# A change to a kernel

A Trainium2 kernel in Tile for eight cores. Each change is traced through the code before it is run; then its result is given, and at the end why.

## The inputs

From the reference program:

~~~python
D_MODEL = 1024
BATCH = 1
SEQ = 1024
DEPTH = 1
N_META = 16
EPS = 1e-6
MLA_HEADS = 8
Q_LORA_RANK = 384
KV_LORA_RANK = 256
QK_NOPE_DIM = 128
QK_ROPE_DIM = 64
V_HEAD_DIM = 128
MLA_WIDTH = MLA_HEADS * V_HEAD_DIM
ROPE_THETA = 10000.0
Q_BLOCK = 128
HGRN_KEY_DIM = 128
HGRN_HEADS = D_MODEL // HGRN_KEY_DIM
HGRN_VAL_DIM = D_MODEL // HGRN_HEADS
HGRN_K_WIDTH = HGRN_HEADS * HGRN_KEY_DIM
HGRN_V_WIDTH = HGRN_HEADS * HGRN_VAL_DIM
CHUNK = 64
SUB_CHUNK = 16
N_SUB = CHUNK // SUB_CHUNK
HGRN_PAD = CHUNK - N_META
D_FF = -(-8 * D_MODEL // (3 * 256)) * 256
IN_SIZES = [Q_LORA_RANK, KV_LORA_RANK, QK_ROPE_DIM,
            HGRN_K_WIDTH, HGRN_K_WIDTH, HGRN_K_WIDTH, HGRN_V_WIDTH, HGRN_V_WIDTH,
            D_MODEL, D_MODEL]
IN_WIDTH = int(sum(IN_SIZES))
IN_SPLIT = [int(v) for v in np.cumsum(IN_SIZES)[:-1]]
kernel_name = "hybrid_mla_hgrn2_gated_encoder"
_drawn_inputs = setup_float32
def setup_float32(seed: int = 0) -> dict:
    key = jax.random.key(0)
    ks = jax.random.split(key, 20)
    f32 = jnp.float32
    nrm = lambda k, shape, fan_in: jax.random.normal(k, shape, f32) * fan_in ** -0.5
    gain = lambda k, shape: 1.0 + 0.02 * jax.random.normal(k, shape, f32)
    return {
        "x": jax.random.normal(ks[0], (BATCH, SEQ, D_MODEL), f32),
        "meta_tokens": jax.random.normal(ks[1], (N_META, D_MODEL), f32),
        "g_mix_pre": gain(ks[2], (DEPTH, D_MODEL)),
        "w_in": nrm(ks[3], (DEPTH, D_MODEL, IN_WIDTH), D_MODEL),
        "g_cq": gain(ks[4], (DEPTH, Q_LORA_RANK)),
        "g_ckv": gain(ks[5], (DEPTH, KV_LORA_RANK)),
        "w_uq": nrm(ks[6], (DEPTH, Q_LORA_RANK, MLA_HEADS * (QK_NOPE_DIM + QK_ROPE_DIM)), Q_LORA_RANK),
        "w_ukv": nrm(ks[7], (DEPTH, KV_LORA_RANK, MLA_HEADS * (QK_NOPE_DIM + V_HEAD_DIM)), KV_LORA_RANK),
        "lb_logits": 0.1 * jax.random.normal(ks[8], (DEPTH + 1, 2, HGRN_K_WIDTH), f32),
        "g_hgrn": gain(ks[9], (DEPTH, HGRN_VAL_DIM)),
        "w_o": nrm(ks[10], (DEPTH, D_MODEL, D_MODEL), D_MODEL),
        "g_mix_post": gain(ks[11], (DEPTH, D_MODEL)),
        "g_ffn_pre": gain(ks[12], (DEPTH, D_MODEL)),
        "w_gate": nrm(ks[13], (DEPTH, D_MODEL, D_FF), D_MODEL),
        "w_up": nrm(ks[14], (DEPTH, D_MODEL, D_FF), D_MODEL),
        "w_down": nrm(ks[15], (DEPTH, D_FF, D_MODEL), D_FF),
        "g_ffn_post": gain(ks[16], (DEPTH, D_MODEL)),
    }
def setup_float32(seed=0):
    import zlib
    import numpy as np
    out = dict(_drawn_inputs(seed))
    spreads = {}
    factors = {'meta_tokens': 2.798,
     'g_cq': 8.0,
     'g_ckv': 8.0,
     'lb_logits': 22.475,
     'g_hgrn': 25.128,
     'g_mix_post': 3.428,
     'g_ffn_pre': 3.474,
     'g_ffn_post': 17.473}
    for name, (base, spread) in spreads.items():
        noise = np.random.default_rng([zlib.crc32(name.encode()), seed]).standard_normal(out[name].shape)
        drawn = base * np.exp(spread * noise) if base else spread * noise
        out[name] = __import__('jax').numpy.asarray(drawn.astype(out[name].dtype))
    for name, factor in factors.items():
        out[name] = (out[name] * factor).astype(out[name].dtype)
    return out
def setup_inputs():
    return {k: jnp.asarray(v).astype(jnp.bfloat16) for k, v in setup_float32(0).items()}
~~~

## The kernel

This version passes the check below. Parts that the changes do not touch are left out, as marked.

~~~python
import numpy as np
import concourse.bass as bass
from concourse import mybir
from concourse.kernels.custom_comms.mesh import (
    tile_mesh_allgather_device,
    tile_mesh_alltoall_device,
)
from concourse.libnrt import (
    PhysicalAddress,
    get_dma_mask_from_physical,
    logical_to_physical_core_id,
)
BF = mybir.dt.bfloat16
F32 = mybir.dt.float32
U8 = mybir.dt.uint8
HF = mybir.dt.float16
AF = mybir.ActivationFunctionType
OP = mybir.AluOpType
AX = mybir.AxisListType
GROUPS = [list(range(8))]
L, T, M = 1040, 1024, 16
D = 1024
DFF = 2816
EPS = 1e-6
NJ = 8
SCALE = 192.0 ** -0.5
ALL = ("core_a", "core_b", "hbm")
def input_shard_spec():
    return {"w_uq": (None, None, ALL), "w_ukv": (None, None, ALL), "lb_logits": (None, None, ALL)}
def _tables():
    inv = 10000.0 ** (-np.arange(0, 64, 2, dtype=np.float32) / 64)
    ang = np.arange(L, dtype=np.float32)[:, None] * inv[None, :].astype(np.float32)
    cos, sin = np.cos(ang).T, np.sin(ang).T
    return np.concatenate([cos, cos, -sin, sin], axis=0).astype(np.float32)
def _bytes(shape, dt):
    n = int(np.prod(shape[1:])) * {BF: 2, HF: 2, F32: 4, U8: 1}[dt]
    return (n + 31) // 32 * 32
class Region:
    def __init__(self, pool, base, limit, name):
        self.pool, self.off, self.end, self.name = pool, base, base + limit, name
    def __call__(self, name, shape, dt):
        n = _bytes(shape, dt)
        assert self.off + n <= self.end, (self.name, name, self.off + n - self.end)
        t = self.pool.tile(list(shape), dt, name=name, tag=name, offset=self.off)
        self.off += n
        return t
def kernel(tc, ins, outs):
    nc = tc.nc
    V, S, G, PE, SY = nc.vector, nc.scalar, nc.gpsimd, nc.tensor, nc.sync
    pid = nc.partition_id()
    x = ins["x"][0]
    w_in = ins["w_in"][0]
    out = outs[0]
    rope_t = nc.inline_tensor(_tables(), name="rope_tab")
    import ml_dtypes
    bf = ml_dtypes.bfloat16
    ident_d = nc.inline_tensor(np.eye(128, dtype=bf), name="ident_tab")
    fold = np.zeros((128, 128), dtype=bf)
    fold[np.arange(64), np.arange(64)] = 1
    fold[64 + np.arange(64), np.arange(64)] = 1
    fold_d = nc.inline_tensor(fold, name="fold_tab")
    sidx, tidx = np.arange(128)[:, None], np.arange(128)[None, :]
    same = (sidx // 32) == (tidx // 32)
    mf = np.tile((same & (sidx <= tidx)).astype(np.uint8), (1, 4))
    mb = np.tile((same & (sidx >= tidx)).astype(np.uint8), (1, 4))
    mask_d = nc.inline_tensor(np.concatenate([mf, mb], axis=1), name="mask_tab")
    with tc.sbuf_pool(name="ar", bufs=1) as pool, tc.psum_pool(name="ps", bufs=1) as psp:
        E0, E_N = 0, 63488
        H0, H_N = E0 + E_N, 53000 // 32 * 32
        R0, R_N = H0 + H_N, 45056
        C0 = R0 + R_N
        RE = Region(pool, E0, E_N, "E")
        RH = Region(pool, H0, H_N, "H")
        RR = Region(pool, R0, R_N, "R")
        RC = Region(pool, C0, 212800 - C0, "C")
        turn = {"big": 0, "sml": 0}
        def bank(name, shape, dt, b):
            return psp.tile(list(shape), dt, name=name, tag=name, offset=2048 * b)
        def big(name):
            turn["big"] += 1
            return bank(name, [128, 1024], F32, 2 * (turn["big"] % 3))
        def sml(name, shape, dt):
            turn["sml"] += 1
            return bank(name, shape, dt, 6 + turn["sml"] % 2)
        xt = [None] * NJ
        def load_x(eng, j, n):
            t = RE("x%d" % j, [128, n, 1024], BF)
            eng.dma_start(t[:], x[j * 128:(j + n) * 128, :].rearrange("(b p) d -> p b d", p=128))
            for i in range(n):
                xt[j + i] = t[:, i, :]
        ident = RC("ident", [128, 128], BF)
        vecs = RC("vecs", [12, 128], BF)
        mhalf = RC("mhalf", [128, 8], F32)
        V.memset(mhalf[:], -0.5)
        mtry = RC("mtry", [128, 1], F32)
        V.memset(mtry[:], 1.0)
        G.tensor_tensor(mtry[:], mtry[:], mhalf[:, 0:1], OP.pow)
        spn_off = RC.off
        spn = RC("spn", [128, 256], BF)
        V.memset(spn[:], 1.0)
        epsc = RC("epsc", [128, 1], F32)
        V.memset(epsc[:], EPS)
        sqw = RC("sqw", [128, 1], F32)
        phalf = RC("phalf", [128, 1], F32)
        V.memset(phalf[:], 0.5)
        meta_x = RE("meta_x", [128, 1024], BF)
        G.memset(meta_x[:], 0.0)
        load_x(SY, 0, 1)
        S.dma_start(ident[:], ident_d[:, :])
        S.dma_start(vecs[0:8, :], ins["g_mix_pre"][0].rearrange("(k p) -> k p", p=128))
        warm = RC("warm", [128, 1], F32)
        S.activation(warm[:], mhalf[:, 0:1], AF.Sigmoid)
        load_x(SY, 1, 1)
        SY.dma_start(vecs[8:12, :], ins["lb_logits"].rearrange("l d w -> (l d) w"))
        load_x(SY, 2, 2)
        load_x(SY, 4, 2)
        load_x(SY, 6, 2)
        SY.dma_start(meta_x[0:16, :], ins["meta_tokens"][:, :])
        hnT = RE("hnT", [128, 8, L], HF)
        wh = RE("wh", [128, 8, 7 * 128], BF)
        w7 = w_in[:, 704:704 + 7168].rearrange("(k p) (s c) -> p k s c", p=128, s=7)
        wc_off = RE.off - E0
        wc = RE("wc", [128, 8, 768], BF)
        def load_head(s):
            SY.dma_start(wh[:, :, s * 128:(s + 1) * 128], w7[:, :, s, bass.ds(pid * 128, 128)])
        for s in (1, 2, 0):
            load_head(s)
        SY.dma_start(wc[:, :, 0:704], w_in[:, 0:704].rearrange("(k p) c -> p k c", p=128))
        vec2 = RC("vec2", [13, 128], BF)
        SY.dma_start(vec2[0:3, :], ins["g_cq"][0].rearrange("(k p) -> k p", p=128))
        SY.dma_start(vec2[3:5, :], ins["g_ckv"][0].rearrange("(k p) -> k p", p=128))
        SY.dma_start(vec2[5:13, :], ins["g_ffn_pre"][0].rearrange("(k p) -> k p", p=128))
        rk = RR("rk", [128, 144], F32)
        SY.dma_start(rk[:, 0:128], rope_t[:, bass.ds(pid * 128 + M, 128)])
        SY.dma_start(rk[:, 128:144], rope_t[:, 0:16])
        foldT = RC("fold", [128, 128], BF)
        SY.dma_start(foldT[:], fold_d[:, :])
        for s in (3, 4, 5, 6):
            load_head(s)
        wuq = RR("wuq", [128, 3, 256], BF)
        SY.dma_start(wuq[:, :, 0:192], ins["w_uq"][0].rearrange("(k p) c -> p k c", p=128))
        wukv = RR("wukv", [128, 2, 256], BF)
        SY.dma_start(wukv[:], ins["w_ukv"][0].rearrange("(k p) c -> p k c", p=128))
        rq = RR("rq", [128, T], F32)
        SY.dma_start(rq[:], rope_t[:, M:L])
        masks = RC("masks", [128, 1024], U8)
        SY.dma_start(masks[:], mask_d[:, :])
        ghg = RC("ghg", [128, 128], BF)
        SY.dma_start(ghg[:], ins["g_hgrn"][0].partition_broadcast(128))
        wo_off = RC.off
        wo = RC("wo", [128, 8, 1024], BF)
        SY.dma_start(wo[:], ins["w_o"][0].rearrange("(k p) c -> p k c", p=128))
        hown = RC("hown", [128, 1024], BF)
        SY.dma_start(hown[:], x[bass.ds(pid * 128, 128), :])
        gpost = RC("gpost", [128, 1024], BF)
        SY.dma_start(gpost[:], ins["g_mix_post"][0].partition_broadcast(128))
        gpost2 = RC("gpost2", [128, 1024], BF)
        SY.dma_start(gpost2[:], ins["g_ffn_post"][0].partition_broadcast(128))
        wg = [None] * 8
        wgs = ins["w_gate"][0].rearrange("(k p) c -> p k c", p=128)
        def load_wg(k):
            wg[k] = pool.tile([128, DFF], BF, name="wg%d" % k, tag="wg%d" % k, offset=E0 + 2 * DFF * k)
            SY.dma_start(wg[k][:], wgs[:, k, :])
        ones = RC("ones", [128, 128], BF)
        G.memset(ones[:], 1.0)
        rst = RH("rst", [128, T], BF)
        G.memset(rst[:], 1.0)
        G.memset(rst[:].rearrange("p (n c) -> p n c", c=128)[:, :, 0:1], 0.0)
        gT_ps = sml("gT_ps", [128, 12], BF)
        gmix = RC("gmix", [128, 12], F32)
        nosync = mybir.DependencyInfo(mybir.DependencyClass.NoSync, mybir.DependencyReason.DATA)
        def after(b, a):
            tc.add_manual_dep(b.ins, a.ins.name, nosync, reason="order")
            return b
        def rstd(o, i, eps):
            p, n = o.shape[0], o.shape[1]
            V.tensor_scalar(o, i, eps, None, OP.add)
            G.tensor_tensor(o, o, mhalf[0:p, 0:n], OP.pow)
        junk = RH("junk", [128, 1024], BF)
        junkv = pool.tile([128, 1024], BF, name="junkv", tag="junkv", offset=RH.off + 8256)
        ssx = RC("ssx", [128, 9], F32)
        rsx = RC("rsx", [128, 9], F32)
        gmb = gmix[:, 0:8].unsqueeze(2)
        identh = RC("identh", [128, 128], HF)
        V.tensor_copy(identh[:], ident[:])
        dg_off = RC.off
        dg_ = [RC("dg%d" % i, [128, 128], HF) for i in range(3)]
        tiles = [(xt[j], 128, M + 128 * j) for j in range(8)] + [(meta_x[:], 16, 0)]
        tps = {}
        def nsq(idx, eng):
            src = tiles[idx][0]
            if eng is S:
                S.activation(junk[:], src, AF.Square, accum_out=ssx[:, idx:idx + 1])
            else:
                V.scalar_tensor_tensor(junkv[:], src, 1.0, src, OP.mult, OP.mult, accum_out=ssx[:, idx:idx + 1])
            G.tensor_scalar(rsx[:, idx:idx + 1], ssx[:, idx:idx + 1], D * EPS, None, OP.add)
            rs_last[0] = G.tensor_tensor(rsx[:, idx:idx + 1], rsx[:, idx:idx + 1], mhalf[:, 0:1], OP.pow)
        rs_last = [None]
        dum0 = bank("dum0", [128, 512], F32, 6)
        def spin(n):
            for _ in range(n):
                PE.matmul(dum0[:, 0:256], ident[:], spn[:], start=True, stop=True)
        def ntr(idx):
            src, np_, col = tiles[idx]
            dg = dg_[idx % 3]
            V.tensor_scalar(dg[:, 0:np_], identh[:, 0:np_], rsx[:, idx:idx + 1], 32.0, OP.mult, OP.mult)
            turn["big"] += 1
            b = 2 * (turn["big"] % 3)
            tp = [bank("tp%d_%d" % (idx, i), [128, 4, 128], F32, b + i) for i in range(2)]
            for k in range(8):
                PE.matmul(tp[k // 4][:, k % 4, 0:np_], src[:, k * 128:(k + 1) * 128], dg[:, 0:np_], start=True, stop=True)
            tps[idx] = tp
        def nev(idx, ks=7):
            src, np_, col = tiles[idx]
            tp = tps[idx]
            for k in range(ks, 8):
                S.activation(hnT[:, k, col:col + np_], tp[1][:, k - 4, 0:np_], AF.Copy, scale=gmix[:, k:k + 1])
            for i in range(2):
                n = 4 if i == 0 else ks - 4
                V.tensor_tensor(hnT[:, 4 * i:4 * i + n, col:col + np_], tp[i][:, 0:n, 0:np_],
                                gmb[:, 4 * i:4 * i + n, :].broadcast_to([128, n, np_]), OP.mult)
        lbd = RC("lbd", [128, 4], F32)
        lb = RC("lb", [128, 4], F32)
        noml = RC("noml", [128, 2], F32)
        def lb_ops():
            V.tensor_tensor(lbd[:, 0:2], gmix[:, 8:10], gmix[:, 10:12], OP.subtract)
            V.tensor_tensor(lbd[:, 2:4], gmix[:, 10:12], gmix[:, 8:10], OP.subtract)
            S.activation(lb[:], lbd[:], AF.Sigmoid)
        def proj_m():
            pm = big("pm")[:, 0:16]
            for k in range(8):
                PE.matmul(pm, wh[:, k, 128:256], hnT[:, k, 0:M], start=(k == 0), stop=(k == 7))
            return lambda: S.activation(sg[0][:, 0:M], pm, AF.Sigmoid)
        sg_off = [RH.off, RH.off + 4160]
        sg = [RH("sg0", [128, L], F32), RH("sg1", [128, T], F32)]
        b_ = [RH("b0", [128, T], F32), RH("b1", [128, T], F32)]
        bm = RH("bm", [128, 16], F32)
        et_ = [RH("et%d" % i, [128, T], BF) for i in range(3)]
        def late(nm):
            o, shp = {"kq1": (wc_off, [128, T]), "th": (wc_off + 2048, [128, 8, 384]), "g1": (wc_off + 8192, [128, 8, 128])}[nm]
            return pool.tile(shp, BF, name="l_" + nm, tag="l_" + nm, offset=E0 + o)
        kk0_off = RR.off
        kk_ = [RR("k0", [128, L], BF), RR("k1", [128, T], BF)]
        qT = RR("qT", [128, T], BF)
        def proj_f(d, h):
            ps = sml("pf%d%d" % (d, h), [128, 512], F32)
            o = (M if d == 0 else 0) + h * 512
            def part(c):
                t0 = M + h * 512 + c * 256
                for k in range(8):
                    PE.matmul(ps[:, c * 256:(c + 1) * 256], wh[:, k, (1 + d) * 128:(2 + d) * 128], hnT[:, k, t0:t0 + 256],
                              start=(k == 0), stop=(k == 7))
            return part, lambda: S.activation(sg[d][:, o:o + 512], ps[:], AF.Sigmoid)
        ET = mybir.EngineType
        with tc.manual_schedule(engines={ET.PE, ET.Activation, ET.DVE, ET.Pool}):
            nsq(0, S)
            nsq(1, V)
            nsq(2, S)
            spin(10)
            PE.transpose(gT_ps[:], vecs[:, :], ident[0:12, 0:12])
            ntr(0)
            V.tensor_copy(gmix[:], gT_ps[:])
            nsq(3, S)
            ntr(1)
            spin(3)
            nev(0, 8)
            ntr(2)
            spin(3)
            nev(1)
            nsq(4, S)
            ntr(3)
            f00, a00 = proj_f(0, 0)
            f00(0)
            nev(2)
            nsq(5, S)
            ntr(4)
            f10, a10 = proj_f(1, 0)
            f10(0)
            nev(3)
            nsq(6, S)
            ntr(5)
            f00(1)
            nev(4)
            nsq(7, S)
            ntr(6)
            nev(5)
            nsq(8, S)
            a00()
            f10(1)
            ntr(7)
            nev(6, 6)
            a10()
            f01, a01 = proj_f(0, 1)
            f01(0)
            ntr(8)
            nev(7, 6)
            nev(8, 8)
            f11, a11 = proj_f(1, 1)
            f11(0)
            f01(1)
            lb_ops()
            a01()
            proj_m()()
            f11(1)
            sig_last = a11()
            V.tensor_scalar(noml[:], lb[:, 2:4], -1.0, None, OP.mult)
            pow_last = rs_last[0]
        for k in range(3):
            load_wg(k)
        for d in range(2):
            V.tensor_scalar(kk_[d][:], sg[d][:], noml[:, d:d + 1], lb[:, 2 + d:3 + d], OP.mult, OP.add)
        for d in range(2):
            ln_last = after(S.activation(sg[d][:], sg[d][:], AF.Ln, scale=lb[:, 2 + d:3 + d], bias=lb[:, d:d + 1]), sig_last)
        after(G.tensor_copy(wc[:, :, 704:736], wc[:, :, 672:704]), pow_last)
        after(G.tensor_copy(wc[:, :, 736:768], wc[:, :, 640:672]), pow_last)
        after(G.tensor_copy(wuq[:, :, 192:224], wuq[:, :, 160:192]), pow_last)
        after(G.tensor_copy(wuq[:, :, 224:256], wuq[:, :, 128:160]), pow_last)
        g2_ps = sml("g2_ps", [128, 14], BF)
        PE.transpose(g2_ps[:, 0:13], vec2[:, :], ident[0:13, 0:13])
        gc = RC("gc", [128, 5], F32)
        V.tensor_scalar(gc[:, 0:3], g2_ps[:, 0:3], float(384.0 ** 0.5), None, OP.mult)
        V.tensor_scalar(gc[:, 3:5], g2_ps[:, 3:5], 16.0, None, OP.mult)
        gffT = RC("gffT", [128, 8], F32)
        V.tensor_copy(gffT[:], g2_ps[:, 5:13])
        hT = RR("hT", [128, 8, 144], HF)
        V.tensor_copy(hT[:, :, 0:128], hnT[:, :, bass.ds(pid * 128 + M, 128)])
        V.tensor_copy(hT[:, :, 128:144], hnT[:, :, 0:M])
        pc = big("pc")
        pcs = [pc[:, 0:144], pc[:, 144:288], pc[:, 288:432], pc[:, 512:656], pc[:, 656:800], pc[:, 800:944]]
        for c in range(6):
            for k in range(8):
                PE.matmul(pcs[c], wc[:, k, c * 128:(c + 1) * 128], hT[:, k, :], start=(k == 0), stop=(k == 7))
        sqc = RR("sqc", [128, 5, 144], BF)
        S.activation(sqc[:, 0:3, :], pc[:, 0:432].rearrange("p (c t) -> p c t", c=3), AF.Square)
        S.activation(sqc[:, 3:5, :], pc[:, 512:800].rearrange("p (c t) -> p c t", c=2), AF.Square)
        ssc = sml("ssc", [128, 2, 144], F32)
        for c in range(3):
            PE.matmul(ssc[:, 0, :], ones[:], sqc[:, c, :], start=(c == 0), stop=(c == 2))
        for c in range(2):
            PE.matmul(ssc[:, 1, :], ones[:], sqc[:, 3 + c, :], start=(c == 0), stop=(c == 1))
        rsc = RR("rsc", [128, 2, 144], F32)
        lnc = RR("lnc", [128, 2, 144], F32)
        epc = RC("epc", [128, 2], F32)
        G.memset(epc[:, 0:1], 384 * EPS)
        G.memset(epc[:, 1:2], 256 * EPS)
        for i in range(2):
            ln_last = S.activation(lnc[:, i, :], ssc[:, i, :], AF.Ln, bias=epc[:, i:i + 1])
        for i in range(2):
            exp0 = after(S.activation(rsc[:, i, :], lnc[:, i, :], AF.Exp, scale=-0.5), ln_last)
        mine = RR("mine", [128, 6, 128], HF)
        cmz = RC("cmz", [128, 2, 128], HF)
        G.memset(cmz[:], 0.0)
        krT = RC("krT", [128, L], HF)
        for c in range(5):
            r = rsc[:, 0 if c < 3 else 1, :]
            V.scalar_tensor_tensor(mine[:, c, :], pcs[c][:, 0:128], gc[:, c:c + 1], r[:, 0:128], OP.mult, OP.mult)
            if c >= 3:
                V.scalar_tensor_tensor(cmz[:, c - 3, 0:16], pcs[c][:, 128:144], gc[:, c:c + 1], r[:, 128:144], OP.mult, OP.mult)
        rkp = RR("rkp", [128, 144], HF)
        V.tensor_tensor(rkp[:], pcs[5], rk[:], OP.mult)
        pkr = sml("pkr", [128, 144], F32)
        PE.matmul(pkr[:], foldT[:], rkp[:], start=True, stop=True)
        V.tensor_copy(mine[:, 5, :], pkr[:, 0:128])
        V.tensor_copy(krT[:, 0:16], pkr[:, 128:144])
        every = RR("every", [128, 8, 768], HF)
        tile_mesh_allgather_device(tc, every[:], mine[:].rearrange("p c t -> p (c t)"), "R p f -> S p R f", replica_groups=GROUPS)
        pq = big("pq")
        sq_ = late("kq1")
        for h in range(2):
            sl = slice(h * 512, (h + 1) * 512)
            for k in range(8):
                PE.matmul(pq[:, sl], wh[:, k, 0:128], hnT[:, k, M + h * 512:M + (h + 1) * 512], start=(k == 0), stop=(k == 7))
            after(S.activation(sq_[:, sl], pq[:, sl], AF.Tanh, scale=0.5), exp0)
            V.scalar_tensor_tensor(qT[:, sl], sq_[:, sl], 1.0, pq[:, sl], OP.add, OP.mult)
        vT = RR("vT", [128, 8, 128], BF)
        vm = RC("vm", [128, 128], BF)
        th = late("th")
        Gt = RC("Gt", [128, 8, 128], BF)
        tga = RC("tga", [128, 8, 128], BF)
        pvm = sml("pvm", [128, 128], F32)
        for k in range(8):
            PE.matmul(pvm[:], hnT[:, k, 0:128], wh[:, k, 384:512], start=(k == 0), stop=(k == 7))
        V.tensor_copy(vm[:], pvm[:])
        g1 = late("g1")
        def gates(jp):
            ps = big("pg%d" % jp)
            for jj in range(2):
                j = 2 * jp + jj
                p5 = ps[:, jj * 512:(jj + 1) * 512]
                for k in range(8):
                    PE.matmul(p5, hnT[:, k, M + 128 * j:M + 128 * (j + 1)], wh[:, k, 384:896],
                              start=(k == 0), stop=(k == 7))
            p3 = ps[:].rearrange("p (j c) -> p j c", j=2)
            sl = slice(2 * jp, 2 * jp + 2)
            S.activation(vT[:, sl, :], p3[:, :, 0:128], AF.Copy)
            after(S.activation(th[:, sl, :], p3[:, :, 128:512], AF.Tanh, scale=0.5), exp0)
            V.scalar_tensor_tensor(g1[:, sl, :], th[:, sl, 0:128], 1.0, p3[:, :, 128:256], OP.add, OP.mult)
        rst1 = rst[:, :]
        V.tensor_tensor_scan(b_[0][:], rst1, sg[0][:, M:L], 0.0, OP.mult, OP.add)
        V.tensor_tensor_scan(b_[1][:, ::-1], rst1, sg[1][:, ::-1], 0.0, OP.mult, OP.add)
        V.tensor_tensor_scan(bm[:], ones[:, 0:16], sg[0][:, 0:M], 0.0, OP.mult, OP.add)
        dm = RH("dm", [128, 16], F32)
        V.tensor_scalar(dm[:], bm[:], -1.0, bm[:, 15:16], OP.mult, OP.add)
        em = RH("em", [128, 16], BF)
        after(S.activation(em[:], dm[:], AF.Exp), exp0)
        ksm = RC("ksm", [128, 128], BF)
        G.memset(ksm[:], 0.0)
        V.tensor_tensor(ksm[:, 0:M], em[:], kk_[0][:, 0:M], OP.mult)
        dt_ = [pool.tile([128, T], F32, name="dt%d" % i, tag="dt%d" % i, offset=sg_off[i]) for i in range(2)]
        cnt = [0, 0]
        def dtmp():
            cnt[0] += 1
            return dt_[cnt[0] % 2]
        def etmp():
            cnt[1] += 1
            return et_[cnt[1] % 3]
        def v4(t):
            return t[:].rearrange("p (n b c) -> p n b c", b=4, c=32)
        def v3(t):
            return t[:].rearrange("p (m c) -> p m c", c=32)
        Asb, kstT, qI, Sbf = [], [], [], []
        Abuf = [[RH("A%d%d" % (d, h), [128, 4, 128], BF) for h in range(2)] for d in range(2)]
        ktbuf = [RH("kstT%d" % d, [128, 8, 128], BF) for d in range(2)]
        qibuf = [RH("qI%d" % d, [128, T], BF) for d in range(2)]
        shoff = {}
        def SH(nm, d):
            if nm not in shoff:
                shoff[nm] = RH.off
                RH.off += 2048
                assert RH.off <= RH.end
            return pool.tile([128, T], BF, name="%s%d" % (nm, d), tag="%s%d" % (nm, d), offset=shoff[nm])
        dec = []
        kT_i = []
        def hgrn_dir(d):
            b, k, q = b_[d], kk_[d], qT
            ko = M if d == 0 else 0
            kv = k[:, ko:ko + T]
            mid = 15 if d == 0 else 16
            end = 31 if d == 0 else 0
            order = [0, 1, 2, 3] if d == 0 else [3, 2, 1, 0]
            dr = dtmp()
            V.tensor_tensor(v3(dr), v3(b), v3(b)[:, :, mid:mid + 1].broadcast_to([128, 32, 32]), OP.subtract)
            e1, e2 = etmp(), etmp()
            after(S.activation(e1[:], dr[:], AF.Exp), exp0)
            after(S.activation(e2[:], dr[:], AF.Exp, scale=-1.0), exp0)
            qd = SH("qd", d)
            kd = SH("kd", d)
            V.tensor_tensor(qd[:], e1[:], q[:], OP.mult)
            V.tensor_tensor(kd[:], e2[:], kv, OP.mult)
            dp = dtmp()
            if d == 0:
                V.tensor_tensor(v4(dp)[:, :, 1:4, :], v4(b)[:, :, 1:4, :], v4(b)[:, :, 0:3, 31:32].broadcast_to([128, 8, 3, 32]), OP.subtract)
                V.tensor_copy(v4(dp)[:, :, 0, :], v4(b)[:, :, 0, :])
            else:
                V.tensor_tensor(v4(dp)[:, :, 0:3, :], v4(b)[:, :, 0:3, :], v4(b)[:, :, 1:4, 0:1].broadcast_to([128, 8, 3, 32]), OP.subtract)
                V.tensor_copy(v4(dp)[:, :, 3, :], v4(b)[:, :, 3, :])
            eP = etmp()
            after(S.activation(eP[:], dp[:], AF.Exp), exp0)
            Db = RH("Db%d" % d, [128, 8, 4], F32)
            after(S.activation(Db[:], v4(dp)[:, :, :, end], AF.Exp), exp0)
            qP = SH("qP", d)
            V.tensor_tensor(qP[:], eP[:], q[:], OP.mult)
            ds_ = dtmp()
            G.tensor_tensor(v3(ds_), v3(b)[:, :, end:end + 1].broadcast_to([128, 32, 32]), v3(b), OP.subtract)
            if d == 0:
                eS = etmp()
            else:
                eS = pool.tile([128, T], BF, name="eS1", tag="eS1", offset=kk0_off)
            eS_i = after(S.activation(eS[:], ds_[:], AF.Exp), exp0)
            if d == 1 and kT_i:
                after(kT_i[0], eS_i)
            ks = SH("ks", d)
            V.tensor_tensor(ks[:], eS[:], kv, OP.mult)
            r0, r1, r2, r3 = order
            Nm = RH("Nm%d" % d, [128, 8, 4], F32)
            Mm = RH("Mm%d" % d, [128, 8, 4], F32)
            Km = RH("Km%d" % d, [128, 8, 4], F32)
            G.memset(Nm[:], 1.0)
            G.memset(Mm[:], 1.0)
            G.memset(Km[:], 1.0)
            G.tensor_copy(Nm[:, :, r1], Db[:, :, r0])
            G.tensor_tensor(Nm[:, :, r2], Db[:, :, r0], Db[:, :, r1], OP.mult)
            G.tensor_tensor(Nm[:, :, r3], Nm[:, :, r2], Db[:, :, r2], OP.mult)
            dc = RH("dec%d" % d, [128, 8], F32)
            G.tensor_tensor(dc[:], Nm[:, :, r3], Db[:, :, r3], OP.mult)
            dec.append(dc)
            G.tensor_copy(Mm[:, :, r2], Db[:, :, r3])
            G.tensor_tensor(Mm[:, :, r1], Db[:, :, r3], Db[:, :, r2], OP.mult)
            G.tensor_tensor(Mm[:, :, r0], Mm[:, :, r1], Db[:, :, r1], OP.mult)
            G.tensor_copy(Km[:, :, r0], Db[:, :, r1])
            G.tensor_copy(Km[:, :, r3], Db[:, :, r2])
            def mulb(eng, o, i, m):
                return eng.tensor_tensor(v4(o), v4(i), m[:, :, :].unsqueeze(3).broadcast_to([128, 8, 4, 32]), OP.mult)
            kst = SH("kst", d)
            kst_i = mulb(G, kst, ks, Mm)
            qi = qibuf[d]
            after(mulb(G, qi, qP, Nm), kst_i)
# ... lines 498 to 503 left out
            A = Abuf[d]
# ... lines 505 to 527 left out
            def mm_b(half):
                pd = sml("pd%d%d" % (d, half), [128, 4, 128], F32)
                for n4 in range(4):
                    n = half * 4 + n4
                    c = slice(n * 128, (n + 1) * 128)
                    PE.matmul(pd[:, n4, :], kd[:, c], qd[:, c], start=True, stop=True)
                V.copy_predicated(A[half][:], masks[:, d * 512:(d + 1) * 512].rearrange("p (n c) -> p n c", n=4), pd[:])
            def kT():
                kt = ktbuf[d]
                tp = sml("ktp%d" % d, [128, 8, 128], BF)
                for n in range(8):
                    PE.transpose(tp[:, n, :], kst[:, n * 128:(n + 1) * 128], ident[:])
                kT_i.append(S.copy(kt[:], tp[:]))
                kstT.append(kt)
# ... lines 542 to 557 left out
        St[0] += [pool.tile([128, 128], F32, name="St%d" % (2 + i), tag="St%d" % (2 + i), offset=o) for i, o in enumerate((spn_off, dg_off))]
        PA, PB, PC = (2 * ((turn["big"] + i) % 3) for i in (1, 2, 3))
# ... lines 560 to 574 left out
        def proj(name, w, k0, nk, b):
            ps = bank(name, [128, 1024], F32, b)
            for h in range(2):
                for k in range(nk):
                    mv = every[:, 4 * h:4 * h + 4, (k0 + k) * 128:(k0 + k + 1) * 128]
                    PE.matmul(ps[:, h * 512:(h + 1) * 512], w[k], mv, start=(k == 0), stop=(k == nk - 1))
            return ps
        def step(d, i):
            a = St[d]
            src = (lambda n: pu0[:, n, :]) if d == 0 else (lambda n: pu1[:, n, :])
            if i == 0:
                V.tensor_copy(a[0][:], src(7))
                m = len(a)
            else:
                n = i - 1 if d == 0 else 7 - i
                m = len(a)
                V.scalar_tensor_tensor(a[i % m][:], a[(i - 1) % m][:], dec[d][:, n:n + 1], src(n), OP.mult, OP.add)
            G.tensor_copy(Sbf[d][:, i if d == 0 else 6 - i, :], a[i % m][:])
# ... lines 593 to 656 left out
        AT = Region(pool, E0 + 45056, E_N - 45056, "AT")
# ... lines 658 to 670 left out
        def recip(j):
            V.reciprocal(rsm[:, j:j + 1], poms[j][:, 128:129])
# ... lines 673 to 680 left out
            def rowmax():
                V.tensor_reduce(mx[:, j:j + 1], ps[:], AX.X, OP.max)
                if j >= 3:
                    recip(j - 3)
                V.tensor_scalar(nb[:, j:j + 1], mx[:, j:j + 1], mxm[:, j:j + 1], -SCALE, OP.max, OP.mult)
            return None, rowmax
        def scores(j):
            scores_parts(j)[1]()
        def exps(j):
            P = Pb[j % 3]
            S.activation(P[:, 0:T], sps[j][:], AF.Exp, scale=SCALE, bias=nb[:, j:j + 1])
            S.activation(P[:, T:L], sm_[:, j, :], AF.Exp, scale=SCALE, bias=nb[:, j:j + 1])
        def transp(j):
            P = Pb[j % 3]
            tq = bank("tq%d" % j, [128, 8, 128], BF, PA + j % 2)
            pom = bank("pom%d" % j, [128, 512], F32, 6 + j % 2 if j < 7 else PC)
            mt = pom[:, 256:512].bitcast(BF).rearrange("p (n c) -> p n c", n=4)
            for n in range(9):
                PE.transpose(tq[:, n, :] if n < 5 else mt[:, n - 5, :], P[:, n * 128:(n + 1) * 128], ident[:])
            tqs[j], poms[j] = (tq, mt), pom
        def evac(j):
            tq, mt = tqs[j]
            PT = pool.tile([128, 9, 128], BF, name="PT%d" % j, tag="PT%d" % j, offset=Tb[j % 3])
            S.copy(PT[:, 0:5, :], tq[:, 0:5, :])
            V.tensor_copy(PT[:, 5:9, :], mt)
            PTs[j] = PT
        def pv_mm(j):
            po = poms[j][:, 0:130]
            for n in range(9):
                PE.matmul(po, PTs[j][:, n, :], vv[:, n, :], start=(n == 0), stop=(n == 8))
        def pv_v(j):
            if j in (5, 6):
                recip(j)
            ma = pool.tile([128, 128], BF, name="ma%d" % j, tag="ma%d" % j, offset=mab + 256 * j)
            V.scalar_tensor_tensor(ma[:], poms[j][:, 0:128], rsm[:, j:j + 1], tga[:, j, :], OP.mult, OP.mult)
            mas[j] = ma
        def mix(j):
            (V if j >= 5 else G).tensor_tensor(mas[j][:], mas[j][:], rr[:, j, :], OP.add)
        pos = {}
        def hgrn_out(g):
            po_ = bank("po_%d" % g, [128, 4, 128], F32, 6 + g)
            for m in range(4):
                n = 4 * g + m
                c = slice(n * 128, (n + 1) * 128)
                o = po_[:, m, :]
                PE.matmul(o, Asb[0][g][:, m, :], vT[:, n, :], start=True, stop=False)
                PE.matmul(o, Asb[1][g][:, m, :], vT[:, n, :], start=False, stop=False)
                if n < 7:
                    PE.matmul(o, qI[1][:, c], Sbf[1][:, n, :], start=False, stop=False)
                PE.matmul(o, qI[0][:, c], Sbf[0][:, n, :], start=False, stop=True)
            pos[g] = po_
        def hgrn_sq(g):
            S.activation(osq[:, 4 * g:4 * g + 4, :], pos[g][:], AF.Square)
        def hgrn_cp(g):
            S.copy(osb[:, 4 * g:4 * g + 4, :], pos[g][:])
        def hgrn_sum(g):
            V.tensor_reduce(sso[:, 4 * g:4 * g + 4], osq[:, 4 * g:4 * g + 4, :], AX.X, OP.add)
        def hgrn_norm():
            G.tensor_scalar(rso[:], sso[:], 4 * 128 * EPS, None, OP.add)
            G.tensor_tensor(rso[:], rso[:], mhalf[:], OP.pow)
            G.tensor_tensor(rr[:], osb[:], Gt[:], OP.mult)
            G.tensor_tensor(rr[:], rr[:], rso[:].unsqueeze(2).broadcast_to([128, 8, 128]), OP.mult)
# ... lines 743 to 783 left out
            def warm_up(n, rhs):
                for _ in range(n):
                    PE.matmul(dum[:], ident[:], rhs, start=True, stop=True)
# ... lines 787 to 806 left out
        wu = pool.tile([128, 8, DFF], BF, name="wu", tag="wu", offset=H0)
        wd = pool.tile([128, 22, 1024], BF, name="wd", tag="wd", offset=R0)
        wus = ins["w_up"][0].rearrange("(k p) c -> p k c", p=128)
        wds = ins["w_down"][0].rearrange("(k p) c -> p k c", p=128)
        fch = [(i * 512, min(512, DFF - i * 512)) for i in range(6)]
        for k in range(3, 8):
            load_wg(k)
        for k in range(0, 8, 2):
            SY.dma_start(wu[:, k:k + 2, :], wus[:, k:k + 2, :])
        G.tensor_copy(wd[:, 0:22, 0:1], mixR[:, 0, 0:22].unsqueeze(2))
        for k in range(0, 22, 4):
            e = min(22, k + 4)
            SY.dma_start(wd[:, k:e, :], wds[:, k:e, :])
        H2 = Region(pool, E0 + 45056, E_N - 45056, "H2")
        def j2(i):
            return pool.tile([128, 1024], BF, name="j2_%d" % i, tag="j2_%d" % i, offset=h2t_end)
        h2t_end = H2.off + 4096 + 2048 + 2048
        py = [bank("py%d" % h, [128, 512], F32, 2 + h)[:, 0:w] for h, w in enumerate((512, 384, 128))]
# ... lines 825 to 827 left out
        HC = [slice(0, 512), slice(512, 896), slice(896, 1024)]
        def stats(ps, o, jk, h):
            S.activation(jk[:, HC[h]], ps[h], AF.Square, scale=1.0 / 32, accum_out=st[:, o + 1 + h:o + 2 + h])
            if h == 0:
                G.tensor_scalar(st[:, o + 1:o + 2], st[:, o + 1:o + 2], EPS, None, OP.add)
            elif h == 1:
                G.tensor_tensor(st[:, o + 1:o + 2], st[:, o + 1:o + 2], st[:, o + 2:o + 3], OP.add)
            else:
                S.activation(st[:, o:o + 1], st[:, o + 3:o + 4], AF.Sqrt, bias=st[:, o + 1:o + 2])
        jk0 = j2(0)
        dum2 = bank("dum2", [128, 512], F32, 1)
        def warm_up2(n):
            for _ in range(n):
                PE.matmul(dum2[:], ident[:], wo[:, 0, 0:512], start=True, stop=True)
# ... lines 842 to 850 left out
        def chunk0(k):
            for u in range(2):
                w = (wg[k][:, 0:512], wu[:, k, 0:512])[u]
                PE.matmul(pgus[0][u][:], h2T[k // 2][:, k % 2, :], w, start=(k == 0), stop=(k == 7))
        def gate_up(i, k, u, b):
            f = fch[i][0] + b * 128
            w = (wg[k][:, f:f + 128], wu[:, k, f:f + 128])[u]
            PE.matmul(pgus[i][u][:, b, :], w, h2n[k // 2][:, k % 2, :], start=(k == 0), stop=(k == 7))
# ... lines 859 to 880 left out
        HX = Region(pool, H0 + 45056, H_N - 45056, "HX")
# ... lines 882 to 896 left out
        for i, (f0, fn) in enumerate(fch):
# ... lines 898 to 905 left out
            if i == 0:
                sl = pool.tile([128, 512], BF, name="sil0", tag="sil0", offset=H2.off)
# ... lines 908 to 912 left out
            else:
                sl = pool.tile([128, 4, 128], BF, name="sil%d" % i, tag="sil%d" % i, offset=H2.off + 1024 * (i % 2))
# ... lines 915 to 923 left out
        jk2 = pool.tile([128, 1024], BF, name="jk2", tag="jk2", offset=E0 + 6144)
        t2 = pool.tile([128, 1024], F32, name="t2", tag="t2", offset=E0 + 2048)
# ... lines 926 to 931 left out
        NP = 4
        W = 1024 // NP
        ob = [pool.tile([128, W], BF, name="ob%d" % h, tag="ob%d" % h, offset=E0 + 8192 + 2 * W * h) for h in range(NP)]
        oall = [pool.tile([128, 8, W], BF, name="oall%d" % h, tag="oall%d" % h, offset=wo_off + 16 * W * h) for h in range(NP)]
# ... lines 936 to 938 left out
        man.__exit__(None, None, None)
        print("SBUF left", {r.name: r.end - r.off for r in (RE, RH, RR, RC, H2)})
        with tc.collective(replica_groups=GROUPS, shared_outs=[o[:] for o in oall], sems=NP) as cc:
            for arm in tc.SwitchCoreId([mybir.EngineType.Pool], n=128):
# ... lines 943 to 955 left out
        with tc.If(pid == 0):
            o4 = out[0].rearrange("(r p) (h f) -> p r h f", p=128, h=NP)
            for h in range(NP):
                S.dma_start(o4[:, 0, h, :], ob[h][:])
                SY.dma_start(o4[:, 1:8, h, :], oall[h][:, 1:8, :])
~~~

## The check

Each version is built for the chip and then run in the instruction-level simulator with its race detector on. The run must end, and the outputs must be finite and agree with the reference within bounds. A version can fail by a data race, a semaphore race, a deadlock, NaN or inf, wrong values, a read of memory that it has not written, or a refusal by the build. The simulator fills memory that was never written with NaN and refuses most reads of bytes that still belong to an earlier tile. Tile gives a tile its slot at its first write; tiles of one tag take their slots in the order in which the code first writes them, while other ready work may be reordered; a deadlock over slots is found when the kernel is built.

## Change 1, to the kernel above

~~~diff
--- before.py
+++ after.py
@@ -114,8 +114,6 @@
         SY.dma_start(vecs[8:12, :], ins["lb_logits"].rearrange("l d w -> (l d) w"))
         load_x(SY, 2, 2)
         load_x(SY, 4, 2)
-        load_x(SY, 6, 2)
-        SY.dma_start(meta_x[0:16, :], ins["meta_tokens"][:, :])
         hnT = RE("hnT", [128, 8, L], HF)
         wh = RE("wh", [128, 8, 7 * 128], BF)
         w7 = w_in[:, 704:704 + 7168].rearrange("(k p) (s c) -> p k s c", p=128, s=7)
@@ -123,7 +121,10 @@
         wc = RE("wc", [128, 8, 768], BF)
         def load_head(s):
             SY.dma_start(wh[:, :, s * 128:(s + 1) * 128], w7[:, :, s, bass.ds(pid * 128, 128)])
-        for s in (1, 2, 0):
+        load_head(1)
+        load_x(SY, 6, 2)
+        SY.dma_start(meta_x[0:16, :], ins["meta_tokens"][:, :])
+        for s in (2, 0):
             load_head(s)
         SY.dma_start(wc[:, :, 0:704], w_in[:, 0:704].rearrange("(k p) c -> p k c", p=128))
         vec2 = RC("vec2", [13, 128], BF)
@@ -274,8 +275,7 @@
             nev(2)
             nsq(5, S)
             ntr(4)
-            f10, a10 = proj_f(1, 0)
-            f10(0)
+            spin(2)
             nev(3)
             nsq(6, S)
             ntr(5)
@@ -283,17 +283,19 @@
             nev(4)
             nsq(7, S)
             ntr(6)
+            f10, a10 = proj_f(1, 0)
+            f10(0)
             nev(5)
             nsq(8, S)
             a00()
+            ntr(7)
             f10(1)
-            ntr(7)
             nev(6, 6)
-            a10()
             f01, a01 = proj_f(0, 1)
             f01(0)
             ntr(8)
             nev(7, 6)
+            a10()
             nev(8, 8)
             f11, a11 = proj_f(1, 1)
             f11(0)
~~~

### Trace

1. The hunks in order.
   - Hunk 1 removes `load_x(SY, 6, 2)` and the meta_x DMA from before `hnT = RE(...)`.
   - Hunk 2 puts both back after `load_head(1)`, ahead of heads 2 and 0. This touches region E offsets and SY queue order.
   - Hunk 3 replaces `f10, a10 = proj_f(1, 0)`, `f10(0)` with `spin(2)`, which writes dum0 in bank 6.
   - Hunk 4 places `proj_f(1, 0)` and `f10(0)` after `ntr(6)`, puts `ntr(7)` ahead of `f10(1)`, and moves `a10()` after `nev(7, 6)`. This touches the sml banks 6 and 7.

2. Region E space. `load_x` allocates through `RE` when called, so x6 (2*1024*2 = 4096 bytes) now follows hnT, wh and wc. The total is unchanged: meta_x 2048, x tiles 8*2048 = 16384, hnT 8*1040*2 = 16640, wh 8*896*2 = 14336, wc 8*768*2 = 12288. The sum is 61696, under 63488.

3. Which offsets move? Before: meta_x 0–2048, x0..x7 2048–18432, hnT 18432–35072, wh 35072–49408, wc 49408–61696. After: x0..x5 end at 14336, hnT 14336–30976, wh 30976–45312, wc 45312–57600, x6 57600–61696. `wc_off = RE.off - E0` is taken before wc, so it is 45312 and follows wc.

4. Fixed-offset tiles over region E. `load_wg(k)` sits at E0+5632k, and k=0..2 covers 0–16896, loaded early. Before, that range held only meta_x and x0..x7. Now it overlaps hnT bytes 14336–16896, because wg2 spans 11264–16896.

5. Does that overlap break anything? wg2 is a pool tile with an explicit offset, first written by the SY DMA in `load_wg(2)`. hnT is still read later by `hT` copies, `pq`, `pvm` and `gates`. Those reads come after `for k in range(3): load_wg(k)` in program order. Once wg2 takes the bytes, a later read of hnT is a read of a released or overlapped tile; if instead the release waits for all hnT accessors, wg2's DMA waits for gates. Each tile's release depends on all its accessors, so the second reading needs testing for a cycle.

6. Cycle test. wg2's DMA on SY would wait until the last hnT reader, `gates(3)` or `pq`. What SY work after wg2 do these readers need? wh, wc, wuq, rk, fold and wo loads are written before `load_wg` in the code, and `load_wg(3..7)`, wu and wd come near the end. The all-gather between them carries `mine`, which derives from hT, wc and pc, and its own SY use, if any, is not printed. `gates` needs hnT, wh and exp0; exp0 derives from ssc and pc, before the gather. None of these reads wg2. hT reads hnT on V, whose predecessors do not wait on SY wg2 either.

7. If SY keeps code order, a blocked wg2 DMA delays later SY instructions. Does anything ahead of `gates` on PE wait for the gather? `pq`, `pvm` and `gates` do not read `every`; the `gates` calls lie in unprinted lines. Their order against `every` readers on PE is not visible, and whether the gather issues from SY is not printed. A deadlock therefore cannot be established; the overlap itself is certain.

8. The same test for the other overlaps. wg3..wg7 end at 45056, loaded after the mixing, when wh and hnT are done; previously they covered wh up to 45056 as well. `AT = Region(E0 + 45056, ...)` covers 45056–63488, holding wh's tail (45056–45312), wc, the late tiles and x6. Before, wh's part was 45056–49408. `late` g1 ends at wc_off+8192+2048 = 55552, inside wc's 57600, so it misses x6. kq1 and th start after wc's readers as before.

9. meta_x: the Pool memset precedes the DMA of rows 0..15, both on the same tile, so the write order is tracked. `tiles` reads `xt[6]`, `xt[7]` after the assignments in the new place. `load_head` is defined before its first call.

10. PSUM turns. big is unchanged: proj_f uses sml only, and ntr order 0..8 stays. sml order: gT_ps, turn 1, bank 7; pf00 turn 2, bank 6; pf10 turn 3, bank 7; pf01 turn 4, bank 6; pf11 turn 5, bank 7. Creation order is still 00, 10, 01, 11, so banks stay.

11. `spin(2)` writes dum0 in bank 6, after `f00(0)` has written pf00 columns 0–255 there, before `f00(1)` and `a00()` read pf00. dum0 is tagged separately at offset 12288. Earlier spins all precede `f00(0)`; dum0's last access was then `spin(3)` after `ntr(2)`. Now dum0's lifetime runs past pf00's first write.

12. Follow it: inside `manual_schedule` PE keeps code order. pf00's first write must take bank 6 from dum0, whose release depends on all accessors, including the matmuls of `spin(2)`. Those sit behind `f00(0)` on the same PE queue, so `f00(0)` waits for its successor: a cycle over the slot. Were the tiles allowed to alias instead, spin's `start=True` matmul would overwrite pf00's columns 0–255, giving wrong sigmoids.

13. `f10(0)` moved: bank 7 is held by gT_ps, read by `V.tensor_copy(gmix...)` early, so it is free. `a10()` reads pf10 after `f10(1)`, and pf11 in bank 7 follows `a10()`; this closes.

14. Weighing: the certain fault is dum0 and pf00 interleaved in one bank, found while building as a cycle between `f00(0)` and `spin(2)`. The hnT/wg2 overlap only delays a load. Wrong values are the second reading; a deadlock is forecast.

Verdict before the run: it deadlocks (chance of passing: 5 in 100).

### Result

The version deadlocked.

~~~text
concourse.bass_interp.DeadlockException: Deadlock detected!
Tile pf00_292 (needed by I-293, InstMatmult from kernel.py::252) is waiting for a slot of tag 'pf00' (without tag= or offset=, a tile's tag is its name) of pool 'ps' (bufs=1); live tiles on the bytes of that tag's free slots: dum0_193.
Tile wg0_470 (needed by I-471, InstDMACopy from kernel.py::164) is waiting for a slot of tag 'wg0' (without tag= or offset=, a tile's tag is its name) of pool 'ar' (bufs=1); live tiles on the bytes of that tag's free slots: meta_x_121.
Tile wg1_472 (needed by I-473, InstDMACopy from kernel.py::164) is waiting for a slot of tag 'wg1' (without tag= or offset=, a tile's tag is its name) of pool 'ar' (bufs=1); live tiles on the bytes of that tag's free slots: x4_134.
Tile wg2_474 (needed by I-475, InstDMACopy from kernel.py::164) is waiting for a slot of tag 'wg2' (without tag= or offset=, a tile's tag is its name) of pool 'ar' (bufs=1); live tiles on the bytes of that tag's free slots: hnT_136, x4_134.
Tile wg3_1435 (needed by I-1436, InstDMACopy from kernel.py::164) is waiting for a slot of tag 'wg3' (without tag= or offset=, a tile's tag is its name) of pool 'ar' (bufs=1); live tiles on the bytes of that tag's free slots: hnT_136.
Tile wg4_1437 (needed by I-1438, InstDMACopy from kernel.py::164) is waiting for a slot of tag 'wg4' (without tag= or offset=, a tile's tag is its name) of pool 'ar' (bufs=1); live tiles on the bytes of that tag's free slots: hnT_136.
Tile wg5_1439 (needed by I-1440, InstDMACopy from kernel.py::164) is waiting for a slot of tag 'wg5' (without tag= or offset=, a tile's tag is its name) of pool 'ar' (bufs=1); live tiles on the bytes of that tag's free slots: hnT_136, wh_137.
Tile wg6_1441 (needed by I-1442, InstDMACopy from kernel.py::164) is waiting for a slot of tag 'wg6' (without tag= or offset=, a tile's tag is its name) of pool 'ar' (bufs=1); live tiles on the bytes of that tag's free slots: wh_137.
[cut]
~~~

## Trying a fix

Step 12 found this fault: `pf00_292` waits for `dum0_193` at 12288, bank 6, because the added `spin(2)` keeps `dum0` alive. The printed wg waits are secondary; the message is cut. The spin needs another bank: bank 7 is free between `gT_ps` and `pf10`.

~~~diff
--- before.py
+++ after.py
@@ -199,7 +199,8 @@
         rs_last = [None]
         dum0 = bank("dum0", [128, 512], F32, 6)
-        def spin(n):
+        dum7 = bank("dum7", [128, 512], F32, 7)
+        def spin(n, dst=dum0):
             for _ in range(n):
-                PE.matmul(dum0[:, 0:256], ident[:], spn[:], start=True, stop=True)
+                PE.matmul(dst[:, 0:256], ident[:], spn[:], start=True, stop=True)
         def ntr(idx):
             src, np_, col = tiles[idx]
@@ -276,5 +277,5 @@
             nsq(5, S)
             ntr(4)
-            spin(2)
+            spin(2, dum7)
             nev(3)
             nsq(6, S)
~~~

`dum0` again ends before `f00(0)`. `dum7` follows the early `gmix` copy out of `gT_ps` and ends before `f10(0)`, so bank 7 passes on in queue order, and no SBUF total changes. The moved region E offsets remain: `wg2` waits for the last reader of `hnT`, and `AT` meets the late tiles at new bytes. Left-out lines could close a cycle there, but the printed order points only to waits, so a pass is likely. Chance of passing: 82 in 100.

The patched version deadlocked.

~~~text
concourse.bass_interp.DeadlockException: Deadlock detected!
Tile P1_1058 (needed by I-1061, InstMemset from kernel.py::663) is waiting for a slot of tag 'P1' (without tag= or offset=, a tile's tag is its name) of pool 'ar' (bufs=1); live tiles on the bytes of that tag's free slots: l_th_611.
Tile s_3_1155 (needed by I-1156, InstMatmult from kernel.py::681) is waiting for a slot of tag 's_3' (without tag= or offset=, a tile's tag is its name) of pool 'ps' (bufs=1); live tiles on the bytes of that tag's free slots: s_1_1099.
Tile PT0_1150 (needed by I-1152, InstTensorCopy from kernel.py::708) is waiting for a slot of tag 'PT0' (without tag= or offset=, a tile's tag is its name) of pool 'ar' (bufs=1); live tiles on the bytes of that tag's free slots: l_g1_624, l_th_611.
[cut]
~~~

### A second try, on top of the first

The first fault is gone: `pf00` and `dum0` no longer appear. The second was hidden behind it. `P1_1058` waits for `l_th_611`, and `PT0_1150` for `l_g1_624` and `l_th_611`; `s_3_1155` waits for `s_1_1099`, likely a consequence. The message is cut. Hunk 2 moved `load_x(SY, 6, 2)` behind `wc`, and `load_x` also allocates, so `wc_off` fell from 49408 to 45312. Thus `th` fell from 51456–57600 to 47360–53504, and `g1` from 57600–59648 to 53504–55552, while `AT` stayed at 45056. `P1`, likely an `AT` tile, now meets `th`, whose remaining readers likely stand behind it in the fixed engine order. The repair must keep x6's late DMA but reserve its 4096 bytes before `hnT`. That restores every shifted offset, also clearing `wg2` from `hnT`.

~~~diff
--- before.py
+++ after.py
@@ -84,6 +84,7 @@
             return bank(name, shape, dt, 6 + turn["sml"] % 2)
         xt = [None] * NJ
-        def load_x(eng, j, n):
-            t = RE("x%d" % j, [128, n, 1024], BF)
+        def load_x(eng, j, n, t=None):
+            if t is None:
+                t = RE("x%d" % j, [128, n, 1024], BF)
             eng.dma_start(t[:], x[j * 128:(j + n) * 128, :].rearrange("(b p) d -> p b d", p=128))
             for i in range(n):
@@ -115,4 +116,5 @@
         load_x(SY, 2, 2)
         load_x(SY, 4, 2)
+        x6 = RE("x6", [128, 2, 1024], BF)
         hnT = RE("hnT", [128, 8, L], HF)
         wh = RE("wh", [128, 8, 7 * 128], BF)
@@ -123,5 +125,5 @@
             SY.dma_start(wh[:, :, s * 128:(s + 1) * 128], w7[:, :, s, bass.ds(pid * 128, 128)])
         load_head(1)
-        load_x(SY, 6, 2)
+        load_x(SY, 6, 2, x6)
         SY.dma_start(meta_x[0:16, :], ins["meta_tokens"][:, :])
         for s in (2, 0):
~~~

Region E is again laid out as in the passing kernel: x6 at 14336–18432, `hnT` from 18432, `wc_off` 49408, total 61696 of 63488. `P1` and `PT0` then meet the same neighbours as before the change. The DMA order of the change stays, and `xt[6]` and `xt[7]` are assigned before use. What remains new is the engine order in the first manual block; bank 7 passes from `gT_ps` to `dum7` to `pf10` in order, so no further cycle is expected. Chance of passing: 93 in 100.

The patched version passed the check.

The run confirms that `dum7` in bank 7 and the early allocation of x6 together clear the build; the patched version was not run on a chip. The patch cures both cycles and keeps the late x6 load, the two spins and the late `f10`, so no part of the change is given up. Try 1's forecast of a likely pass was wrong: a second cycle remained, and the printed lines do not show how it closes. That `P1` is an `AT` tile and that readers of `th` stand behind it remain guesses at left-out lines. The early x6 was not run alone.

## Why change 1 failed

The rule that decides both faults: a tile's slot is free only after the last accessor of every tile written earlier on its bytes, so a first write placed ahead of such an accessor in a kept engine order never starts. It follows from Tile's release, which depends on all accessors, and from `tc.manual_schedule`. Before the change the last `spin(3)`, after `ntr(2)`, stood before `f00(0)`; the change put `spin(2)`, an accessor of `dum0`, behind it on the same engine.

The second fault is one of allocation order. `load_x` also takes space in region E, so moving the call moves every tile behind it, while `AT` and the wg tiles have fixed offsets. With x6 ahead of `hnT`, `th` started at 51456, and the left-out order of the attention tiles fitted that layout. The order that closed the second cycle is likely in left-out lines.

On a chip. The build stops while the instructions are being ordered, so no program exists and nothing reaches a chip.

The trace in hindsight. The forecast was right, by the right cause. Steps 11 and 12 decided it, with the bank from step 10's turn count. The slot wait in the message rules out the aliasing branch of step 12.

The trace missed the second fault. Step 3 has the moved offsets right, and step 8 puts the late tiles inside `AT`, but it asks only whether `g1` misses x6 and whether `wc` is done with. It does not ask which `AT` tiles now meet `th` and `g1`, nor who still reads those.

Two statements need mending. Step 11 says that `f00(1)` reads `pf00`; it writes columns 256–511, and only `a00()` reads the tile. Step 14 says that the overlap of `hnT` and `wg2` only delays a load, which is more than step 7 had established. Steps 10 and 12 hold.

The doubt of step 7, whether `wg2` over `hnT` alone could block, stays open: the patched version moves `hnT` back to 18432, past the end of `wg2` at 16896, and no run tested that overlap alone.

To carry over. When a filler matmul is added to a hand-ordered PE stream, check that no other tile on its target's PSUM bank is first written between the target's first write and the filler's new last use. When a moved call also allocates, recount every later offset, and test each fixed-offset tile that now overlaps a different earlier tile against that tile's last use.
